# A change to a kernel

A Trainium2 kernel in raw Bass. Each change is traced through the code before it is run; then its result is given, and at the end why.

## The inputs

From the reference program:

~~~python
D_MODEL = 1024
BATCH = 1
SEQ = 256
DEPTH = 2
N_META = 16
D_ATTN = D_MODEL // 2
D_RNN = D_MODEL - D_ATTN
N_HEADS = 8
QK_NOPE = 64
QK_ROPE = 32
QK_HEAD = QK_NOPE + QK_ROPE
V_HEAD = D_ATTN // N_HEADS
Q_LORA = 384
KV_LORA = 256
ROPE_BASE = 10000.0
N_RNN_BLOCKS = 8
RNN_BLOCK = D_RNN // N_RNN_BLOCKS
CONV_W = 4
LRU_C = 8.0
D_FF = 2816
N_EXPERTS = 8
TOP_K = 2
D_FF_EXPERT = 1408
Q_BLOCK = 128
EPS = 1e-6
N_DENSE = (DEPTH + 1) // 2
N_MOE = DEPTH // 2
SPLITS = (Q_LORA, Q_LORA + KV_LORA, Q_LORA + KV_LORA + QK_ROPE, Q_LORA + KV_LORA + QK_ROPE + D_RNN)
D_IN = Q_LORA + KV_LORA + QK_ROPE + 2 * D_RNN
kernel_name = "hymba_mla_rglru_moe_trunk"
~~~

The reference program's inputs, by name, type and shape:

~~~text
x: float32 [1, 256, 1024]
positions: int32 [1, 256]
meta_tokens: float32 [16, 1024]
norm_mix_g: float32 [2, 1024]
w_in: float32 [2, 1024, 1696]
q_norm_g: float32 [2, 384]
w_uq: float32 [2, 384, 768]
kv_norm_g: float32 [2, 256]
w_ukv: float32 [2, 256, 1024]
q_head_g: float32 [2, 96]
k_head_g: float32 [2, 96]
conv_w: float32 [2, 4, 512]
conv_b: float32 [2, 512]
w_a: float32 [2, 8, 64, 64]
b_a: float32 [2, 512]
w_i: float32 [2, 8, 64, 64]
b_i: float32 [2, 512]
lru_lambda: float32 [2, 512]
attn_out_g: float32 [2, 512]
rnn_out_g: float32 [2, 512]
w_out: float32 [2, 1024, 1024]
norm_ffn_g: float32 [2, 1024]
ffn_w_gate: float32 [1, 1024, 2816]
ffn_w_up: float32 [1, 1024, 2816]
ffn_w_down: float32 [1, 2816, 1024]
router_w: float32 [1, 1024, 8]
moe_w_gate: float32 [1, 8, 1024, 1408]
moe_w_up: float32 [1, 8, 1024, 1408]
moe_w_down: float32 [1, 8, 1408, 1024]
~~~

## The kernel

This version passes the check below. Parts that the changes do not touch are left out, as marked.

~~~python
import concourse.bass as bass
from concourse import mybir
from concourse.alu_op_type import AluOpType as ALU
from contextlib import ExitStack, contextmanager
import numpy as np
F32 = mybir.dt.float32
F32R = mybir.dt.float32r
I32 = mybir.dt.int32
U32 = mybir.dt.uint32
ACT = mybir.ActivationFunctionType
AX = mybir.AxisListType
P = 128
D = 1024
KD = D // P
SEQ, NMETA = 256, 16
T = SEQ + NMETA
DEPTH = 2
DH2 = D // 2
CH = DH2 // P
NH, NOPE, ROPE = 8, 64, 32
QKH = NOPE + ROPE
VH = DH2 // NH
QL, KVL = 384, 256
QC, KVC = QL // P, KVL // P
D_IN = QL + KVL + ROPE + 2 * DH2
CONV = 4
FF = 2816
FC = FF // P
NE, FE = 8, 1408
FEC = FE // P
EPS = 1e-6
TILES = [(0, NMETA), (NMETA, P), (NMETA + P, P)]
RAW = 4
SLOT = 3072
SPL = 4
PIECE = 1536
# ... lines 37 to 44 stand in the diff
C_ID, C_LT = 0, P
C_MASK = 2 * P
C_IOTA = C_MASK + T
C_E8 = C_IOTA + 2 * P
C_ROT = C_E8 + NE
C_FREQ = C_ROT + P
C_PAIR = C_FREQ + 1
C_QR = C_PAIR + 6
C_KR = C_QR + 8
C_LATQ, C_LATK = C_KR + 4, C_KR + 5
C_OWN = C_LATK + 1
C_TOK = C_OWN + ROPE
C_LAST = C_TOK + 2
C_QUART = C_LAST + 2
C_RANK = C_QUART + 1
C_CAP = C_RANK + NE
C_ALL = C_CAP + NE
def constants():
    c = np.zeros((P, C_ALL), np.float32)
    c[:, C_ID:C_ID + P] = np.eye(P)
    c[:, C_LT:C_LT + P] = np.tril(np.ones((P, P)), -1)
    c[:, C_MASK + T - P:C_MASK + T] = np.triu(np.full((P, P), -1e30), 1)
    c[:, C_IOTA:C_IOTA + 2 * P] = np.arange(2 * P)
    c[:, C_E8:C_E8 + NE] = np.arange(NE)
    for g in range(P // ROPE):
        for m in range(ROPE * g, ROPE * g + ROPE // 2):
            c[m + ROPE // 2, C_ROT + m] = -1.0
            c[m, C_ROT + m + ROPE // 2] = 1.0
        c[g * ROPE:(g + 1) * ROPE, C_QR + g // 2 * 4 + g % 2] = 1 / QKH
    freq = np.float32(10000.0) ** (-np.arange(0, ROPE, 2, dtype=np.float32) / np.float32(ROPE))
    c[:, C_FREQ] = np.tile(freq, 2 * P // ROPE)
    c[0:NOPE, C_PAIR + 2], c[NOPE:P, C_PAIR + 3] = 1 / QKH, 1 / QKH
    c[:, C_KR + 2:C_KR + 4] = 1 / QKH
    c[:, C_LATQ], c[:, C_LATK] = 1 / QL, 1 / KVL
    for h in range(NH):
        c[h * NMETA:(h + 1) * NMETA, C_OWN + h] = 1.0
    for t in range(2):
        c[:, C_TOK + t] = np.arange(t * P, (t + 1) * P)
        c[:, C_LAST + t] = -np.arange(t * P, (t + 1) * P)
    c[:, C_QUART] = np.arange(P) // TOK
    c[:, C_RANK:C_RANK + NE] = ORDER_OF
    c[:, C_CAP:C_CAP + NE] = [TOK * n for n in CAPS]
    return c
ROWS = {}
_n = 0
for _name, _k in (("norm_mix_g", KD), ("norm_ffn_g", KD), ("q_norm_g", QC), ("kv_norm_g", KVC), ("attn_out_g", CH),
                  ("rnn_out_g", CH), ("conv_w", CONV * CH), ("conv_b", CH), ("b_a", CH), ("b_i", CH),
                  ("lru_lambda", CH), ("q_head_g", 1), ("k_head_g", 1), ("q_rope_g", 1)):
    ROWS[_name] = (_n, _k)
    _n += DEPTH * _k
NROWS = _n
def columns(inputs):
    c = np.zeros((P, P), np.float32)
    for name, (first, per) in ROWS.items():
        a = inputs["q_head_g" if name == "q_rope_g" else name]
        if name == "q_rope_g":
            c[:, first:first + DEPTH] = np.tile(a[:, NOPE:QKH], (1, P // ROPE)).T
        elif per == 1:
            c[0:QKH, first:first + DEPTH] = a.T
        else:
            c[:, first:first + DEPTH * per] = a.reshape(DEPTH * per, P).T
    return c
def expert_rows(inputs):
    both = []
    for name in ("moe_w_gate", "moe_w_up"):
        a = inputs[name][0].reshape(NE, KD // 2, 2, P, FE)
        both.append(np.ascontiguousarray(a.transpose(0, 1, 3, 2, 4)).reshape(NE, KD // 2, P, 2 * FE))
    rows = [QUART * j + P * m + p for m in range(2) for j in range(4) for p in range(P)]
    for b in range(3):
        rows += [QUART * b + 2 * P + p for p in range(QUART - 2 * P)]
        rows += [QUART * 3 + 2 * P + TOK * b + p for p in range(TOK)]
    a = inputs["moe_w_down"][0][:, rows].reshape(NE, FEC, P, D)
    return both[0], both[1], np.ascontiguousarray(a.transpose(0, 2, 1, 3)).reshape(NE, P, FEC * D)
def tokens_last(inputs):
    rows = np.concatenate([inputs["meta_tokens"].reshape(NMETA, D), inputs["x"].reshape(SEQ, D)])
    return np.ascontiguousarray(rows.T.reshape(KD, P, T).transpose(1, 0, 2))
def tiles(l):
    return (0, 1, 2) if l < DEPTH - 1 else (1, 2)
def first_token(l):
    return TILES[tiles(l)[0]][0]
class Block:
    def __init__(self, bank, order, before, per_order=0, per_before=0):
        self.bank, self.order, self.before = bank, order, before
# ... lines 128 to 134 left out
        self.order, self.before, self.blocks, self.turn = 0, [0] * 8, {}, 0
    def add(self, name, bank=None):
# ... lines 137 to 273 left out
TILES0 = [sum(CAPS[:i]) for i in range(NE + 1)]
SLOTS = TOK * TILES0[NE]
HALF = (SLOTS - TOK * CAPS[0]) // 2
# ... lines 277 to 310 left out
def build(nc, ins, out):
# ... lines 312 to 314 left out
    with ExitStack() as ctx:
        def sem(name):
            return ctx.enter_context(nc.semaphore(name))
        def sb(name, shape, dt=F32, to=ctx):
            return to.enter_context(nc.sbuf_tensor(name, shape, dt))
# ... lines 320 to 346 left out
        rnv = sb("rnv", [P, 3])
        rnr = sb("rnr", [P, 3])
        rnd = sb("rnd", [P, 3])
        rt = sb("rt", [P, 3, NH])
        rv = sb("rv", [P, 5])
        hba = sb("hba", [P, DEPTH * CH])
        hbi = sb("hbi", [P, DEPTH * CH])
        gqk = sb("gqk", [P, DEPTH])
        sp4 = sb("sp4", [P, DEPTH * CH])
        spt = sb("spt", [P, 4, DEPTH * CH])
        small = sb("small", [P, 3, 5, NH])
        eps = sb("eps", [P, 1])
        nsp4 = sb("nsp4", [P, DEPTH * CH])
        scr = sb("scr", [P, 32])
        rw = sb("rw", [P, KD, NE])
        rr3 = sb("rr3", [P, 3])
        mixer = ExitStack()
        xr = sb("xr", [P, CH, T + CONV - 1], to=mixer)
        gt = sb("gt", [P, CH, T], to=mixer)
        xc = sb("xc", [P, CH, T], to=mixer)
        ta = sb("ta", [P, CH, T], to=mixer)
        tb = sb("tb", [P, CH, T], to=mixer)
        kr = sb("kr", [P, 3, T], to=mixer)
        qT = sb("qT", [P, NH, T], to=mixer)
        kT = sb("kT", [P, NH, T], to=mixer)
        vt = sb("vt", [P, 3, DH2], to=mixer)
        other = ExitStack()
        ksq = sb("ksq", [P, NH, T], to=other)
        other.close()
        mx = sb("mx", [P, 2, CH, T], F32R, to=mixer)
        latent = ExitStack()
        cq = sb("cq", [P, QC, T], to=latent)
        ckv = sb("ckv", [P, KVC, T], to=latent)
        latent.close()
        pT = sb("pT", [P, 3, 2 * P], to=mixer)
        osb = sb("osb", [P, 2, DH2], to=mixer)
        pm = kr[:, :, :].rearrange("p a t -> p (a t)")[:, DH2:DH2 + 2 * P].rearrange("p (a n) -> p a n", a=2)
        ckvm = osb[:, 1, P:P + KVC * P].rearrange("p (k n) -> p k n", k=KVC)
        mixer.close()
        other = ExitStack()
        rnh = sb("rnh", [P, CH, T + CONV - 1], F32R, to=other)
        rnl = sb("rnl", [P, CH, T], F32R, to=other)
        other.close()
        dense = ExitStack()
        ahi = sb("ahi", [P, FC, T], F32R, to=dense)
        alo = sb("alo", [P, FC, T], F32R, to=dense)
        aff = sb("aff", [P, 2, T], to=dense)
        tff = sb("tff", [P, 2, T], to=dense)
        gsf = sb("gsf", [P, 2, T], to=dense)
        dense.close()
        load = ExitStack()
        below = sb("below", [P, 3 * D + 2 * P], to=load)
        posi = sb("posi", [P, SEQ], I32, to=load)
        rope = sb("rope", [P, 4, T], to=load)
        load.close()
        moe = ExitStack()
        sel = sb("sel", [P, 2, NE + 1], to=moe)
        gate = sb("gate", [P, 2, NE + 1], to=moe)
        pos = sb("pos", [P, 2, NE + 1], to=moe)
        lgt = sb("lgt", [P, 2, NE], to=moe)
        pick = sb("pick", [P, 2, 2, NE], to=moe)
        top = sb("top", [P, 2, 8], to=moe)
        topi = sb("topi", [P, 2, 8], U32, to=moe)
        topf = sb("topf", [P, 2, 8], to=moe)
        rtmp = sb("rtmp", [P, 6, NE], to=moe)
        flag = sb("flag", [P, 1], I32, to=moe)
        wtok = sb("wtok", [P, 2, NE], to=moe)
        cnt = sb("cnt", [P, 2, NE], to=moe)
        key = sb("key", [P, NE], to=moe)
        rank = sb("rank", [P, NE], to=moe)
        perm = sb("perm", [P, NE, NE], to=moe)
        turned_to = sb("turned_to", [P, 2, NE, NE], to=moe)
        posr = sb("posr", [P, 2, NE], to=moe)
        facts = sb("facts", [P, 2, NE], to=moe)
        gater = sb("gater", [P, 2, NE], to=moe)
        eid = sb("eid", [P, NE], I32, to=moe)
        gcol = sb("gcol", [P, 2, NE, 4], to=moe)
        gsel = sb("gsel", [P, 2, 4], to=moe)
        slotg = sb("slotg", [P, 2, 3, 3], to=moe)
        sloti = sb("sloti", [P, 2, 3], I32, to=moe)
# ... lines 427 to 433 stand in the diff
        products = ExitStack()
        hact = sb("hact", [P, 3, QUART], to=products)
        hx = sb("hx", [P, 2, 3, QUART], to=products)
        other = ExitStack()
        acc = sb("acc", [P, 2, D], to=other)
        other.close()
        ysb = sb("ysb", [P, 2, 3, D // 4], to=products)
        end = sb("end", [P, SLOT], to=products)
        products.close()
        moe.close()
        landed = [sem(f"landed{n}") for n in range(RAW)]
        hi_done = sem("hi_done")
        lo_done = sem("lo_done")
        expert_in = [sem(f"expert_in{n}") for n in range(PLACES)]
        chunk_used = sem("chunk_used")
        filled = sem("filled")
        emptied = [sem(f"emptied{b}") for b in range(8)]
        x_in = [sem(f"x{n}_in") for n in range(PARTS)]
        first_in = [sem(f"first{n}_in") for n in range(PARTS - 1)]
        part_used = sem("part_used")
        con_in = sem("con_in")
        vec_in = sem("vec_in")
        pos_in = sem("pos_in")
        rw_in = sem("rw_in")
        gdiag_in = sem("gdiag_in")
        grow_in = sem("grow_in")
        out_done = sem("out_done")
        zeroed = sem("zeroed")
        ready0 = sem("ready0")
        vec_done = sem("vec_done")
        hba_done = sem("hba_done")
        h_done = sem("h_done")
        nsq_done = sem("nsq_done")
        uhi_done = sem("uhi_done")
        ulo_done = sem("ulo_done")
        u_done = sem("u_done")
        squares = sem("squares")
        rows_root = sem("rows_root")
        rows_done = sem("rows_done")
        var_done = sem("var_done")
        rstd_done = sem("rstd_done")
        rsb_done = sem("rsb_done")
        cq_raw = sem("cq_raw")
        lat_done = sem("lat_done")
        krg_done = sem("krg_done")
        krsq_done = sem("krsq_done")
        xc_done = sem("xc_done")
        ti_done = sem("ti_done")
        th_done = sem("th_done")
        s_done = sem("s_done")
        decay_done = sem("decay_done")
        root_done = sem("root_done")
        v0_done = sem("v0_done")
        spread_done = sem("spread_done")
        pm_done = sem("pm_done")
        b_done = sem("b_done")
        gt_done = sem("gt_done")
        gsq_done = sem("gsq_done")
        ginner = sem("ginner")
        gtanh = sem("gtanh")
        osq_done = sem("osq_done")
        rnn_done = sem("rnn_done")
        ksq_done = sem("ksq_done")
        qrot_done = sem("qrot_done")
        n2_filled = sem("n2_filled")
        n2_part = sem("n2_part")
        n2_root = sem("n2_root")
        n1_root = sem("n1_root")
        rn_power = sem("rn_power")
        qscale_done = sem("qscale_done")
        sc_done = sem("sc_done")
        exp_done = sem("exp_done")
        pv_done = sem("pv_done")
        on_done = sem("on_done")
        mixhi = sem("mixhi")
        mixlo = sem("mixlo")
        rnlo = sem("rnlo")
        gs_done = sem("gs_done")
        sgff = sem("sgff")
        aff_done = sem("aff_done")
# ... lines 514 to 521 left out
        nsum_done = sem("nsum_done")
# ... lines 523 to 596 left out
        def tile_of(i, g):
            at = TOK * (TILES0[i] + g)
            return slice(at, at + TOK)
        def quarter(j):
            return slice(TOK * j, TOK * (j + 1))
# ... lines 602 to 740 left out
        def _(pool):
# ... lines 742 to 857 left out
            for i in range(NE):
# ... lines 859 to 861 left out
                for g in range(CAPS[i]):
# ... lines 863 to 878 left out
        def _(act):
# ... lines 880 to 1184 left out
            def spread_out(side, g):
                act.activation(hx[:, side, g, 0:2 * P], ps[:, 3 + g, 0:2 * P], ACT.Copy)
                act.activation(hx[0:QUART - 2 * P, side, g, 2 * P:QUART], ps[0:QUART - 2 * P, 3 + g, 2 * P:QUART], ACT.Copy)
                for b in range(3):
                    q = act.activation(hx[P - TOK:P, side, g, 2 * P + TOK * b:2 * P + TOK * (b + 1)],
                                       ps[quarter(b), 3 + g, QUART:QUART + TOK], ACT.Copy)
                q.then_inc(turn_out, 1)
            def tanh_gates(i):
# ... lines 1193 to 1195 left out
                for g in range(CAPS[i]):
                    act.activation(sg[:, g, :], ps[:, g, 0:QUART], ACT.Tanh, scale=slotg[:, i % 2, g, 1:2]).then_inc(tanh_done, 1)
            def turned_tiles(i):
                for g in range(0, CAPS[i], 2):
                    act.wait_ge(turn_full, TILES0[i] + g + 1)
                    spread_out(i % 2, g)
            def results(i):
# ... lines 1203 to 1208 left out
                for g in range(CAPS[i]):
# ... lines 1210 to 1215 left out
            act.activation(xs[:, 0:4, 0:TOK * CAPS[0]], ps[:, 3, 0:4 * TOK * CAPS[0]].rearrange("p (k n) -> p k n", k=4), ACT.Copy)\
# ... lines 1217 to 1221 left out
            for u in range(0, 2 * KD, 2):
                act.wait_ge(xg_full, 2 + u + 1)
                act.activation(xs[:, u // 2, TOK * CAPS[0]:TOK * CAPS[0] + HALF], ps[:, GATHER_BANKS[u % 5], 0:HALF], ACT.Copy)\
# ... lines 1225 to 1235 left out
            with act.If(more > 0):
                with act.Fori(0, 2 * NE) as q:
                    act.wait_ge(xg_full, 2 + 2 * KD + 1 + q)
                    for b in range(2):
                        v = ps[:, 3 + b, 0:4 * 3 * TOK].rearrange("p (k n) -> p k n", k=4)
                        x = act.activation(xs[:, 4 * b:4 * b + 4, 0:3 * TOK], v, ACT.Copy)
# ... lines 1242 to 1257 left out
        def _(dve):
# ... lines 1259 to 1675 left out
            hot(0, 0, pos, TOK * CAPS[0]).then_inc(hot_done, 1)
# ... lines 1677 to 1698 left out
            dve.tensor_copy(xs[:, 4:KD, 0:TOK * CAPS[0]], ps[:, 4, 0:4 * TOK * CAPS[0]].rearrange("p (k n) -> p k n", k=4))\
                .then_inc(xg_dve, 1)
            for i in range(1, NE):
                q = hot(i, TOK * TILES0[i], posr, TOK * CAPS[i])
# ... lines 1703 to 1740 left out
            def spread_out(side, g):
                dve.tensor_copy(hx[:, side, g, 0:2 * P], ps[:, 3 + g, 0:2 * P])
                dve.tensor_copy(hx[0:QUART - 2 * P, side, g, 2 * P:QUART], ps[0:QUART - 2 * P, 3 + g, 2 * P:QUART])
                for b in range(3):
                    q = dve.tensor_copy(hx[P - TOK:P, side, g, 2 * P + TOK * b:2 * P + TOK * (b + 1)],
                                        ps[quarter(b), 3 + g, QUART:QUART + TOK])
                q.then_inc(turn_out, 1)
            def slots_of(i):
# ... lines 1749 to 1752 left out
                slots(i % 2, CAPS[i])
            def silu_of(i):
                dve.wait_ge(tanh_done, TILES0[i + 1])
                silu(CAPS[i])
            shares()
            slots_of(0)
            for u in range(1, 2 * KD, 2):
                dve.wait_ge(xg_full, 2 + u + 1)
                dve.tensor_copy(xs[:, u // 2, TOK * CAPS[0] + HALF:SLOTS], ps[:, GATHER_BANKS[u % 5], 0:HALF]).then_inc(xg_dve, 1)
            silu_of(0)
            for i in range(NE):
# ... lines 1764 to 1766 left out
                products(i % 2, CAPS[i])
# ... lines 1768 to 1773 left out
            with dve.If(more > 0):
                for p in range(2):
# ... lines 1776 to 1780 left out
                    link(dve.tensor_scalar(posr[:, :, :], posr[:, :, :], -TOK * (3.0 if p else 2.0), None, ALU.add))
                    with dve.Fori(0, NE) as i:
                        q = NE * p + i
                        dve.wait_ge(scattered, 16 * TILES0[NE] + 48 * q)
                        for t in range(2):
                            dve.tensor_scalar(onehot[:, t, 0:3 * TOK], con[:, C_IOTA:C_IOTA + 3 * TOK],
# ... lines 1787 to 1802 left out
        def _(pe):
# ... lines 1804 to 2236 left out
            def gather_first(part, b):
                for c in range(4):
                    for t in range(2):
                        at = t * D + (4 * b + c) * P
                        q = pe.matmul(ps[:, 3 + b, 3 * TOK * c:3 * TOK * (c + 1)], part[:, at:at + P], onehot[:, t, 0:3 * TOK],
                                      start=part is tokh and not c and not t, stop=part is tokl and t == 1, skip_group_check=True)
                return q
            def slot_values(at, cap, gates):
                for g in range(cap):
                    for t in range(2):
                        for j in range(4):
                            hot = onehot[:, t, at + TOK * g:at + TOK * (g + 1)].bitcast(F32)
# ... lines 2249 to 2264 left out
            def down_row(i, side, g, w, kk, k):
                bk, cols = down_at(i, g)
                for j in range(4):
                    at = k * D + j * (D // 4)
                    q = pe.matmul(ps[quarter(j), bk, cols], hx[:, side, g, TOK * kk:TOK * (kk + 1)], w[:, at:at + D // 4],
# ... lines 2270 to 2292 left out
            def gather_rest():
                pe.wait_ge(rest_hot, 1)
                for u in range(2 * KD):
# ... lines 2296 to 2300 left out
                    for part in (tokh, tokl):
                        for t in range(2):
                            at = t * D + kk * P
                            q = pe.matmul(ps[:, GATHER_BANKS[u % 5], 0:HALF], part[:, at:at + P],
                                          onehot[:, t, 3 * TOK + hf * HALF:3 * TOK + (hf + 1) * HALF],
# ... lines 2306 to 2310 left out
            for what, i in WEIGHTS:
# ... lines 2312 to 2328 left out
                for c in range(4):
# ... lines 2330 to 2338 left out
                    elif what == "down" and i == NE - 1 and c == 3:
                        last_down(i, i % 2, CAPS[i], last, w)
                        pe.wait_ge(tile_down, CAPS[i])
                        pe.nop().then_inc(chunk_used, 2)
                    elif what == "down":
                        down(i, i % 2, CAPS[i], w, c)
                    else:
                        project(0 if what == "gate" else 3, lambda kk, g: xs[:, kk, tile_of(i, g)], CAPS[i], w, c)
                    if what == "gate" and i and c == 1:
                        for g in range(CAPS[i - 1]):
# ... lines 2349 to 2352 left out
                        slot_values(TOK * TILES0[i], CAPS[i], lambda t: gcol[:, t, i, :])
                    if what == "down" and i == NE - 2 and not c:
                        for g in range(CAPS[NE - 1]):
# ... lines 2356 to 2358 left out
                if what == "gate" and not i:
                    pe.wait_ge(gates_done, 1)
                    pe.wait_ge(xg_act, 1)
                    slot_values(0, CAPS[0], lambda t: gcol[:, t, 0, :])
# ... lines 2363 to 2411 left out
~~~

## The check

Each version is built for the chip and then run in the instruction-level simulator with its race detector on. The run must end, and the outputs must be finite and agree with the reference within bounds. A version can fail by a data race, a semaphore race, a deadlock, NaN or inf, wrong values, a read of memory that it has not written, or a refusal by the build. The simulator fills memory that was never written with NaN and refuses most reads of bytes that still belong to an earlier tile. The race detector takes semaphore waits and drains, with what follows from them, as order. Queue order serves between TensorE's matmuls and transposes, except in the row-tile case below; on another engine it does not order a compute instruction's write after an earlier compute instruction's read, whatever the distance. It also counts as data races, when nothing orders them, two engines on one PSUM bank and 32-partition quadrant, reads included; two matmuls from different row tiles of one tiling mode into one bank and quadrant; and two Pool instructions in which different Q7 cores both read or both write the same 16 partitions, the cores being counted from each operand's start partition. A wait on an engine's compute instruction covers its earlier compute instructions. Most reads of SBUF or PSUM bytes last written under another tensor's name are refused, padding included.

## Change 1, to the kernel above

~~~diff
--- before.py
+++ after.py
@@ -37,8 +37,8 @@
 GC = 256
 QUART = FE // 4
 TOK = 32
-CAPS = (3, 2, 3, 2, 3, 2, 3, 3)
-ORDER_OF = (0, 1, 4, 2, 5, 3, 6, 7)
+CAPS = (3, 2, 3, 2, 3, 2, 3, 2)
+ORDER_OF = (0, 1, 5, 2, 6, 3, 7, 4)
 EXTRA = 4
 SPARE, LATE, END, TEMP = RAW + EXTRA, RAW + EXTRA + 1, RAW + EXTRA + 3, RAW + EXTRA + 4
 PLACES = TEMP + 1
@@ -427,7 +427,7 @@
         onehot = sb("onehot", [P, 2, SLOTS], F32R, to=moe)
         xs = sb("xs", [P, KD, SLOTS], to=moe)
         sg = sb("sg", [P, 3, QUART], to=moe)
-        beyond_qT = sb("beyond_qT", [P, 48], to=moe)
+        beyond_qT = sb("beyond_qT", [P, 48 + 10 * (21 * TOK - SLOTS)], to=moe)
         first = ExitStack()
         temp = sb("temp", [P, SLOT], to=first)
         first.close()
~~~

### Trace

1. The diff, in order.
 - Hunk 1a: `CAPS` changes its last entry from 3 to 2. This feeds `TILES0`, `SLOTS`, `HALF`, every `range(CAPS[i])`, and column block `C_CAP`.
 - Hunk 1b: `ORDER_OF` changes from (0,1,4,2,5,3,6,7) to (0,1,5,2,6,3,7,4). This feeds column block `C_RANK`.
 - Hunk 2: `beyond_qT` grows from 48 to `48 + 10 * (21 * TOK - SLOTS)` columns. `onehot` and `xs` shrink with `SLOTS`.

2. Numbers. `TILES0` becomes 0,3,5,8,10,13,15,18,20, where the last value was 21. `SLOTS` is 32*20 = 640 (was 672). `HALF` is (640-96)/2 = 272 (was 288).

3. Is `ORDER_OF` still a permutation that fits the caps? It holds 0..7 once each. The cap-2 places 1, 3, 5, 7 take ranks 1, 2, 3, 4. Before, cap 2 went to ranks 1, 2, 3 and cap 3 to 0, 4, 5, 6, 7. Now cap 3 goes to 0, 5, 6, 7. Only rank 4 loses a tile, and both constants follow from the same tables, so place and capacity agree.

4. What if the rank-4 expert has more than 64 tokens? `C_CAP` then holds 64 for place 7, and the path under `dve.If(more > 0)` exists for the excess. Its first pass subtracts 64 and the second another 96, with 96 positions each: 64..159 and 160..255. All 256 tokens are covered for a cap of 2. The computation of `more` and the masking of served slots are left out. Cap-2 places existed before, and the visible shifts suit them.

5. The gather. `gather_first` uses columns 0:96, unchanged because `CAPS[0]` is 3. `gather_rest` reads `3*TOK + hf*HALF`: 96..368 and 368..640, which ends exactly at `SLOTS`. Each output is 272 fp32 = 1088 bytes, inside one 2048-byte bank. ScalarE writes `xs` 96..368 and VectorE 368..640; they are disjoint and complete.

6. The boundary 368 is no longer a tile edge. Can a tile be read with only one half written? Tile 11 is slots 352..384, inside expert 4 (tiles 10..12, slots 320..416). The former boundary 384 also fell inside expert 4, so that expert needed both halves then too. Experts 1..3 still lie wholly in the first half (up to 320), and 5..7 wholly in the second. A per-expert wait therefore needs the same halves. The wait lines before `project` are left out.

7. `hot(i, TOK * TILES0[i], posr, TOK * CAPS[i])` for i = 7 writes 576..640; for i = 6, 480..576. No slot of `onehot` is left unwritten below 640.

8. Places by address. `onehot` loses 2*32*4 = 256 bytes and `xs` 8*32*4 = 1024, 1280 in total. `beyond_qT` gains 10*32*4 = 1280. `temp`, `hact`, `hx`, `ysb`, `acc` and `end` keep their addresses, and the SBUF total is unchanged.

9. Does the shift of `xs` and `sg` meet new neighbours? The mixer runs roughly: `xr` 0..4400, `gt` to 8752, `xc` to 13104, `ta` to 17456, `tb` to 21808, `kr` to 25072, `qT` to 33776. Small MoE tiles take about 2.4 KiB before `onehot`. `xs` moves from about 7.7K..29.2K to 7.5K..28.0K: still `gt` through `qT`. `sg` moves from 29.2K to 28.0K, inside `qT` both times. `onehot` stays over `xr` and `gt`. Thus no new tensor is overlaid. `beyond_qT` has no printed access.

10. Last expert's trips. `turned_tiles(7)` on ScalarE now runs g = 0 only, waiting `turn_full` >= 18+1; VectorE's share g = 1 is in a left-out line. Places 1, 3 and 5 already run this split with cap 2 on side 1. `tanh_gates(7)` increments `tanh_done` twice, and `silu_of(7)` waits for `TILES0[8]` = 20, the sum of all trips.

11. The tail: `pe.wait_ge(tile_down, CAPS[i])` becomes 2, matched to `last_down(i, i % 2, CAPS[i], ...)`. The fallback wait `16 * TILES0[NE] + 48 * q` starts at 320 = 16*20, one scatter per tile. `xg_full` counts `2 + 2*KD + 1 + q`, which does not depend on caps. The bodies of `last_down`, `down_at` and `results` are left out; a fixed 3 there would be the danger, but no printed line has one.

12. Weighing. The riskiest new access is the read of `xs` tile 11 across 368. It is covered by the fact that expert 4 straddled the halves before, and the addresses by the 1280-byte compensation in `beyond_qT`. Every printed count of the last expert's tiles scales with `CAPS`. The forecast is a pass, with doubt left for the hidden tail and the overflow path.

Verdict before the run: it passes the check (chance of passing: 75 in 100).

### Result

The version passed the check. It also gave the right result on a Trainium2 chip.

## Why change 1 passed

A near version failed with a data race:

~~~text
RaceCondition: Single-core race (core 0)
WRITE(temp) without proper synchronization with prior op READ(qT) which is Pool instruction #83, but this WRITE is only synchronized with Pool instructions through #77. The current op is SDMA packets on HWDGE queue of SP (qSPDynamicHW) engines 0,1,2,3,4,5,6,7,8,9,10,11,12,13,14,15 (#78 on engine 0).
Prior Instruction I-1232 :  PL TensorTensor wait:S[nsq_done]>=31 out=[dt.float32@qT_set+16:[[2176, 128], [1, 256]]] in=[dt.float32@qT_set+16:[[2176, 128], [1, 256]], dt.float32@qT_set+1648:[[2176, 128], [1, 256]]] op=AluOpType.add  update:S[nsum_done]++1
[cut]
~~~

From that version to this one:

~~~diff
--- before.py
+++ after.py
@@ -428,5 +428,5 @@
         xs = sb("xs", [P, KD, SLOTS], to=moe)
         sg = sb("sg", [P, 3, QUART], to=moe)
-        beyond_qT = sb("beyond_qT", [P, 48], to=moe)
+        beyond_qT = sb("beyond_qT", [P, 48 + 10 * (21 * TOK - SLOTS)], to=moe)
         first = ExitStack()
         temp = sb("temp", [P, SLOT], to=first)
~~~

The place most easily broken is the start of `temp`. `SLOTS` falls from 672 to 640, so `onehot` loses 256 bytes per partition and `xs` 1024. In the near version nothing made that up, and `temp` moved down 1280 bytes.

Sizes added up with each tensor padded to 32 bytes (the padding is inferred) put `qT` at 25088..33792 from the start of `mixer`. In the kernel before the change `beyond_qT` ends at 33792, exactly where `qT` ends. Without the compensation `temp` starts at 32512, element 1856 of a `qT` row. The Pool add in the message reads elements 1648..1903 of that row, so the SP DMA into `temp` meets it. That DMA is ordered only after Pool instruction #77, and the read is #83.

`48 + 10 * (21 * TOK - SLOTS)` gives 368 columns. The factor 10 is the two rows of `onehot` plus the eight of `xs`, so 320 extra columns return the 1280 bytes and `temp` starts past `qT` again. The DMA's wait is left out; only its reach is known, from the message.

The deciding rule, from the check and the message: a DMA write over bytes that another engine reads needs a semaphore path from that read. Here the bytes are kept apart instead.

The trace in hindsight. The forecast was right. Step 8 decided it: 1280 bytes lost, 1280 regained, `temp` kept in place. It did not say what a moved `temp` would meet. Step 9 listed `qT` but looked only at `xs`, `sg` and `onehot`, and step 12 ranked tile 11 of `xs` as the riskiest access, while the near run shows it was the end of `qT`. Steps 4, 6, 10 and 11 leaned on left-out lines (`more`, the waits before `project`, VectorE's tile, `last_down`). The pass settles the waits and tail for the test's inputs; whether these took the overflow path is not shown.

To carry over. When a size constant shrinks tensors in a stack that reuses earlier tensors' bytes, compute where each later tensor now starts, above all one filled early by DMA. Check that its old lower neighbour's last readers are covered by the DMA's wait or that padding holds the start in place.
